# A change to a kernel

A Trainium2 kernel in raw Bass. Each change is traced through the code before it is run; then its result is given, and at the end why.

## The inputs

From the reference program:

~~~python
D_MODEL = 2048
BATCH = 1
SEQ = 1024
DEPTH = 1
CHUNK = 64
N_MEM = 256
EPS = 1e-6
ROPE_THETA = 10000.0
A_HEADS = 16
A_KV_HEADS = 2
A_GROUP = A_HEADS // A_KV_HEADS
A_HEAD_DIM = 64
A_WINDOW = 128
A_WIN_CHUNKS = A_WINDOW // CHUNK
A_WIDTH = A_HEADS * A_HEAD_DIM
B_HEADS = 4
B_NOPE = 128
B_ROPE = 64
B_V = 128
B_Q_RANK = 512
B_KV_RANK = 256
B_WIDTH = B_HEADS * B_V
Q_BLOCK = 128
M_HEADS = 4
M_HEAD_DIM = 128
M_WIDTH = M_HEADS * M_HEAD_DIM
MIX_WIDTH = A_WIDTH + B_WIDTH + M_WIDTH
IN_SPLITS = (A_WIDTH, A_KV_HEADS * A_HEAD_DIM, A_KV_HEADS * A_HEAD_DIM, A_WIDTH,
             B_Q_RANK, B_KV_RANK, B_ROPE, B_WIDTH,
             M_WIDTH, M_WIDTH)
IN_WIDTH = sum(IN_SPLITS)
kernel_name = 'hybrid_swa_mla_memxattn_gated_layer'
_drawn_inputs = setup_inputs
def setup_inputs(seed: int = 0) -> dict:
    key = jax.random.key(seed)
    ks = jax.random.split(key, 24)
    def nrm(k, shape, scale):
        return jax.random.normal(k, shape, dtype=jnp.float32) * scale
    def gain(k, shape):
        return 1.0 + 0.02 * jax.random.normal(k, shape, dtype=jnp.float32)
    x = nrm(ks[0], (BATCH, SEQ, D_MODEL), 1.0)
    mem = nrm(ks[1], (BATCH, N_MEM, D_MODEL), 1.0)
    offset = jax.random.randint(ks[2], (BATCH, 1), 0, 16, dtype=jnp.int32) * CHUNK
    positions = (offset + jnp.arange(SEQ, dtype=jnp.int32)[None, :]).astype(jnp.int32)
    return {
        'x': x,
        'mem': mem,
        'positions': positions,
        'g_in': gain(ks[3], (DEPTH, D_MODEL)),
        'w_in': nrm(ks[4], (DEPTH, D_MODEL, IN_WIDTH), D_MODEL ** -0.5),
        'a_g_q': gain(ks[5], (DEPTH, A_HEAD_DIM)),
        'a_g_k': gain(ks[6], (DEPTH, A_HEAD_DIM)),
        'a_sinks': nrm(ks[7], (DEPTH, A_HEADS), 0.5),
        'b_g_cq': gain(ks[8], (DEPTH, B_Q_RANK)),
        'b_w_q_up': nrm(ks[9], (DEPTH, B_Q_RANK, B_HEADS * (B_NOPE + B_ROPE)), B_Q_RANK ** -0.5),
        'b_g_ckv': gain(ks[10], (DEPTH, B_KV_RANK)),
        'b_w_kv_up': nrm(ks[11], (DEPTH, B_KV_RANK, B_HEADS * (B_NOPE + B_V)), B_KV_RANK ** -0.5),
        'b_g_q_nope': gain(ks[12], (DEPTH, B_NOPE)),
        'b_g_q_rope': gain(ks[13], (DEPTH, B_ROPE)),
        'b_g_k_nope': gain(ks[14], (DEPTH, B_NOPE)),
        'b_g_k_rope': gain(ks[15], (DEPTH, B_ROPE)),
        'm_g_mem': gain(ks[16], (DEPTH, D_MODEL)),
        'm_w_kv': nrm(ks[17], (DEPTH, D_MODEL, 2 * M_WIDTH), D_MODEL ** -0.5),
        'm_g_q': gain(ks[18], (DEPTH, M_HEAD_DIM)),
        'm_g_k': gain(ks[19], (DEPTH, M_HEAD_DIM)),
        'w_o': nrm(ks[20], (DEPTH, MIX_WIDTH, D_MODEL), MIX_WIDTH ** -0.5),
    }
def setup_inputs(seed=0):
    import zlib
    import numpy as np
    out = dict(_drawn_inputs(seed))
    spreads = {}
    factors = {'g_in': 8.0,
     'a_g_q': 8.0,
     'a_g_k': 8.0,
     'a_sinks': 8.0,
     'b_g_cq': 8.0,
     'b_g_ckv': 8.0,
     'b_g_q_nope': 8.0,
     'b_g_q_rope': 8.0,
     'b_g_k_nope': 8.0,
     'b_g_k_rope': 8.0,
     'm_g_mem': 8.0,
     'm_g_q': 8.0,
     'm_g_k': 8.0}
    for name, (base, spread) in spreads.items():
        noise = np.random.default_rng([zlib.crc32(name.encode()), seed]).standard_normal(out[name].shape)
        drawn = base * np.exp(spread * noise) if base else spread * noise
        out[name] = __import__('jax').numpy.asarray(drawn.astype(out[name].dtype))
    for name, factor in factors.items():
        out[name] = (out[name] * factor).astype(out[name].dtype)
    return out
~~~

## The kernel

This version passes the check below. Parts that the changes do not touch are left out, as marked.

~~~python
from contextlib import ExitStack
import concourse.bass as bass
import numpy as np
from concourse import mybir
F32 = mybir.dt.float32
F32R = mybir.dt.float32r
I32 = mybir.dt.int32
ALU = mybir.AluOpType
ACT = mybir.ActivationFunctionType
X = mybir.AxisListType.X
XY = mybir.AxisListType.XY
P = 128
D = 2048
SEQ = 1024
KT = D // P
# ... lines 16 to 39 left out
CPG = KT // 2
G_LAST = G_MEM0 - 1
CH_KR = G_LAST * CPG
CH_MEM = G_MEM0 * CPG + 2
CH_OUT = CH_MEM + 2 * CPG
NCH = CH_OUT + (D // HALF) * CPG
# ... lines 46 to 53 left out
        self.engine, self.sem, self.n = engine, sem, 0
# ... lines 55 to 60 left out
    before = [s.n for s in steps]
# ... lines 62 to 71 left out
def first(group):
    return CPG * group + (2 if group == G_LAST else 0)
def below(c, n):
    return c < n if isinstance(c, int) else True
def layer(nc, io):
    with ExitStack() as ctx:
        def sem(name):
            return ctx.enter_context(nc.semaphore(name))
# ... lines 80 to 120 left out
        T = at("T", [P, 8, HALF], F32, RT)
# ... lines 122 to 160 left out
        uq_hi = up_at("uq_hi", [P, 4, 768], F32R)
        uq_raw_at = R1 + 16384 + 12288
        uq_lo = up_at("uq_lo", [P, 4, 768], F32R)
        ukv_hi = up_at("ukv_hi", [P, 2, 1024], F32R)
        ukv_raw_at = R1 + 16384 + 24576 + 8192
        ukv_lo = up_at("ukv_lo", [P, 2, 1024], F32R)
        uq_raw = at("uq_raw", [P, 4, 768], F32, uq_raw_at)
        ukv_raw = at("ukv_raw", [P, 2, 1024], F32, ukv_raw_at)
# ... lines 169 to 191 left out
        ps = ctx.enter_context(nc.psum_tensor("ps", [P, 8, HALF], F32))
        def scratch(name, shape):
            return nc.dram_tensor(name, shape, F32, kind="Internal").ap()
        kv_s = scratch("kv_s", [SEQ, HALF])
        cq_s = scratch("cq_s", [SEQ, BQR])
        aq_s = scratch("aq_s", [SEQ, 2, HALF])
        mq_s = scratch("mq_s", [SEQ, HALF])
        gate_s = scratch("gate_s", [KT, P, SEQ])
        km_s = scratch("km_s", [NMEM, HALF])
        vm_s = scratch("vm_s", [NMEM, HALF])
        row_s = scratch("row_s", [3, SEQ])
        w_loaded = [sem(f"w_loaded{i}") for i in range(RAW)]
        hi_ready, lo_ready, w_used = sem("hi_ready"), sem("lo_ready"), sem("w_used")
        x0_loaded = [sem(f"x0_loaded{i}") for i in range(2)]
        x_loaded = [sem(f"x_loaded{i}") for i in range(KT // 2)]
        h_hi_ready, h_lo_ready = sem("h_hi_ready"), sem("h_lo_ready")
        sq_ready, sq_used, sum_ready = sem("sq_ready"), sem("sq_used"), sem("sum_ready")
        row_stored, col_loaded, col_ready = sem("row_stored"), sem("col_loaded"), sem("col_ready")
        rs_stored, rs_row_loaded = sem("rs_stored"), sem("rs_row_loaded")
        consts_loaded, pool_consts = sem("consts_loaded"), sem("pool_consts")
        angles_ready, trig_ready = sem("angles_ready"), sem("trig_ready")
        acc_done, acc_free, mem_done, mem_free = sem("acc_done"), sem("acc_free"), sem("mem_done"), sem("mem_free")
        t_square, t_ready = sem("t_square"), sem("t_ready")
        t_stored, ms_ready, rr_ready = sem("t_stored"), sem("ms_ready"), sem("rr_ready")
# ... lines 216 to 222 stand in the diff
        uq_loaded, ukv_loaded, up_hi, up_lo = sem("uq_loaded"), sem("ukv_loaded"), sem("up_hi"), sem("up_lo")
        u_loaded = [sem(f"u_loaded{i}") for i in range(2)]
        u_turned, u_chi, u_clo, u_up_q, u_up, u_sq = (
            sem("u_turned"), sem("u_chi"), sem("u_clo"), sem("u_up_q"), sem("u_up"), sem("u_sq"))
        u_q_out, u_kv_out = sem("u_q_out"), sem("u_kv_out")
        u_ms, u_rr, u_done, u_qn, u_kn, u_qr = (
            sem("u_ms"), sem("u_rr"), sem("u_done"), sem("u_qn"), sem("u_kn"), sem("u_qr"))
        u_qn_kept, u_kn_kept, u_qr_kept, qr_copied = (
            sem("u_qn_kept"), sem("u_kn_kept"), sem("u_qr_kept"), sem("qr_copied"))
        class Attention:
            def __init__(self, b):
                self.q_loaded = [sem(f"{b}_q_loaded{i}") for i in range(2)]
                self.gates_loaded = sem(f"{b}_gates_loaded")
                self.turned, self.qT = sem(f"{b}_turned"), sem(f"{b}_qT")
                self.scored, self.max, self.exp = sem(f"{b}_scored"), sem(f"{b}_max"), sem(f"{b}_exp")
                self.p, self.p_turned, self.pT = sem(f"{b}_p"), sem(f"{b}_p_turned"), sem(f"{b}_pT")
                self.pv, self.gated = sem(f"{b}_pv"), sem(f"{b}_gated")
        A, B, M = Attention("a"), Attention("b"), Attention("m")
        a_v_loaded = [sem(f"a_v_loaded{i}") for i in range(2)]
        kn_loaded, kn_turned, kn_kept = sem("kn_loaded"), sem("kn_turned"), sem("kn_kept")
        km_loaded, vm_loaded, km_turned, km_kept = sem("km_loaded"), sem("vm_loaded"), sem("km_turned"), sem("km_kept")
        res_loaded = [sem(f"res_loaded{i}") for i in range(2)]
        out_stored = sem("out_stored")
        N_CONSTS = 4
# ... lines 247 to 253 stand in the diff
        MEM_BANKS = ((3, 4), (5, 6))
        LAST_BANKS = (2, 3, 4, 5, 6, 7, 0, 1)
        BSTEPS = [(h, t) for h in range(BH) for t in range(TT)]
        def rotary_place(t):
            return (2, slice(0, 256)) if t < TT - 3 else (1, slice(256 * (t % 2), 256 * (t % 2) + 256))
        @block.sync
        def _(sp):
            def load_w(n, slot, first=False):
                if not first:
                    sp.wait_ge(hi_ready, n - (RAW - 1))
                    sp.wait_ge(lo_ready, n - (RAW - 1))
                sp.dma_start(w_raw[:, slot, :], io["w"][n]).then_inc(w_loaded[slot], 16)
            def load_x(k2):
                sp.dma_start(x_raw[:, 2 * k2:2 * k2 + 2, :],
                             io["xT"][2 * k2:2 * k2 + 2].rearrange("k p s -> p k s")).then_inc(x_loaded[k2], 16)
            load_w(0, 0, first=True)
            for k in range(2):
                sp.dma_start(x_raw[:, k, :], io["xT"][k]).then_inc(x0_loaded[k], 16)
            load_w(1, 1, first=True)
            load_x(1)
            load_w(2, 2, first=True)
            for k2 in range(2, KT // 2):
                load_x(k2)
            mid = CH_OUT // RAW * RAW
            with sp.Fori(1, mid // RAW) as i:
                for s in range(RAW):
                    load_w(i * RAW + s, s)
            n = mid
            while n < CH_OUT:
                load_w(n, n % RAW)
                n += 1
            sp.wait_ge(w_used, CH_MEM)
            for t in range(TT):
                if t >= 2:
                    sp.wait_ge(u_turned, t - 1)
# ... lines 289 to 295 stand in the diff
            def load_q(c, par):
                wait(sp, A.turned, c - 1)
                sp.dma_start(a_q[:, par, :], aq[bass.ds(c * CHUNK, CHUNK), :]).then_inc(A.q_loaded[par], 16)
            def load_v(c, par):
                wait(sp, A.pv, c - 1)
                row = max(c - 1, 0) if isinstance(c, int) else c - 1
                sp.dma_start(a_v[:, par, :], kv_s[bass.ds(row * CHUNK, P), P:2 * P]).then_inc(a_v_loaded[par], 16)
            def load_a(i):
                for par in range(2):
                    c = i * 2 + par
                    load_v(c, par)
                    if below(c + 4, NCHUNK):
                        load_q(c + 4, par)
                if isinstance(i, int) and i == 0:
                    sp.wait_ge(u_done, TT)
                    sp.dma_start(vM[:], vm_s.rearrange("(t p) n -> p t n", p=P)).then_inc(vm_loaded, 16)
                if isinstance(i, int) and i == 0:
                    sp.wait_ge(u_qr_kept, 2 * TT)
                    for o in range(2):
                        sp.dma_start(q_rope[64 - 64 * o:128 - 64 * o, :, o, :], q_rope[64 * o:64 * o + 64, :, o, :]
                                     ).then_inc(qr_copied, 16)
            load_q(0, 0)
            load_q(1, 1)
            load_q(2, 0)
            load_q(3, 1)
            pipelined(sp, NCHUNK // 2, load_a)
            def load_mq(t, par):
                wait(sp, M.turned, t - 1)
                sp.dma_start(c_q[:, par, :], mq_s[bass.ds(t * P, P), :]).then_inc(M.q_loaded[par], 16)
            sp.wait_ge(A.turned, NCHUNK)
            for t in range(6):
                load_mq(t, t % 2)
            sp.wait_ge(B.p_turned, len(BSTEPS))
# ... lines 329 to 336 left out
            with sp.Fori(n // RAW, NCH // RAW) as i:
# ... lines 338 to 342 left out
        def _(pool):
# ... lines 344 to 350 left out
            pool.dma_start(row_gains[:], io["rows"].to_broadcast([P, row_gains.shape[-1]])).then_inc(consts_loaded, 16)
            pool.dma_start(posi[:], io["positions"]).then_inc(consts_loaded, 16)
            for o in range(2):
                pool.dma_start(sinks[64 * o:64 * o + 64, :], io["sinks"][o:o + 1, :].to_broadcast([64, AJ])
# ... lines 355 to 373 left out
                                ALU.pow).then_inc(rr_ready, 1)
                roots[0] += 1
            pool.wait_ge(sq_used, KT)
            rms_col(0, sumsq[:], SEQ, rs_col)
            pool.dma_start(row_s[2].rearrange("(t p) -> p t", p=P), rs_col[:], allow_slow_non_contiguous=True
                           ).then_inc(rs_stored, 16)
            pool.wait_ge(rs_stored, 16)
            pool.dma_start(rs_row[:], row_s[2:3, :].to_broadcast([P, SEQ])).then_inc(rs_row_loaded, 16)
            rows = lambda a: a.rearrange("(t p) n -> p t n", p=P)
            for post in range(NTOK):
                if post in ROOTS:
                    root(ROOTS[post])
                if post < G_GATE0:
                    dst = {G_KV: kv_s, G_CQ: cq_s, G_AQ0: aq_s[:, 0, :], G_AQ1: aq_s[:, 1, :],
                           G_MQ: mq_s}[post]
                    dst, src = rows(dst), T[:]
                else:
                    j = 4 * (post - G_GATE0)
                    dst = gate_s[j:j + 4].rearrange("c p s -> p c s")
                    src = T[:].rearrange("p (c h) n -> p c (h n)", h=2)
                if post == NTOK - 1:
                    pool.wait_ge(w_used, first(G_LAST) + 2)
                    for q in range(4):
                        pool.dma_start(mem_raw[:, 4 * q:4 * q + 4, :], io["memT"][4 * q:4 * q + 4].rearrange("k p s -> p k s")
# ... lines 398 to 421 stand in the diff
                g.tensor_tensor(rr[:, 0:12], ss[:, 0:12], mhalf[:].to_broadcast([P, 12]), ALU.pow).then_inc(u_rr, 1)
            pool.wait_ge(u_up, TT)
            for i in range(NCHUNK // 2):
                wait(pool, A.gates_loaded, 16 * i)
                wait(pool, A.gated, 2 * i - 4)
                tok = slice(i * P, (i + 1) * P)
                pool.dma_start(mixed[:, 0:AJ, tok], gate_s[0:AJ, :, tok].rearrange("j p s -> p j s")
                               ).then_inc(A.gates_loaded, 16)
            for h in range(BH):
                wait(pool, B.gates_loaded, 16 * h)
                pool.wait_ge(A.gated, NCHUNK - 2 * (BH - h))
                pool.dma_start(mixed[:, AJ + h, :], gate_s[AJ + h]).then_inc(B.gates_loaded, 16)
            for i in range(TT // 2):
                wait(pool, M.gates_loaded, 16 * i)
                pool.wait_ge(B.gated, TT * (i + 1) - 1)
                tok = slice(2 * i * P, 2 * (i + 1) * P)
                pool.dma_start(mixed[:, AJ + BH:KT, tok], gate_s[AJ + BH:KT, :, tok].rearrange("j p s -> p j s")
                               ).then_inc(M.gates_loaded, 16)
            xr = io["x"].rearrange("(t p) n -> p t n", p=P)
            yr = io["y"].rearrange("(t p) n -> p t n", p=P)
            pool.wait_ge(M.gated, TT)
            for og in range(OUT_GROUPS + 2):
                if og >= 2:
                    buf = (S, T)[og % 2]
                    parts = 1 if og - 2 < OUT_GROUPS - 1 else 4
                    for part in range(parts):
                        a, b = TT * part // parts, TT * (part + 1) // parts
                        pool.wait_ge(acc_free, TT * (NTOK + og - 2) + b)
# ... lines 450 to 456 left out
        def gate_sigmoid(act, a, group):
            act.wait_ge(acc_free, TT * (group + 1))
            act.wait_ge(t_stored, 16 * group)
            a.activation(T[:], S[:], ACT.Sigmoid).then_inc(t_square, 1)
        @block.scalar
        def _(act):
            a = nc.scalar
            act.dma_start(cols[:], io["cols"]).then_inc(g_loaded, 16)
            def high(n):
                act.wait_ge(w_loaded[n % RAW], 16 * (n // RAW + 1))
                wait(act, w_used, n - SPLIT + 1)
                a.activation(w_hi[:, n % SPLIT, :], w_raw[:, n % RAW, :], ACT.Copy).then_inc(hi_ready, 1)
# ... lines 469 to 473 left out
            for c in range(CPG):
                high(c)
                for k in X_TILES[c]:
                    act.wait_ge(x_loaded[k // 2] if k >= 2 else x0_loaded[k], 16)
                    a.activation(h_hi[:, k, :], x_raw[:, k, :], ACT.Copy, scale=g_x[:, k:k + 1]).then_inc(h_hi_ready, 1)
# ... lines 479 to 482 left out
            def evacuate(group):
                if group == 0:
                    act.wait_ge(col_ready, 1)
                wait(act, t_ready, group)
                for t in range(TT):
                    if t < TT - 1:
                        act.wait_ge(acc_done, (TT - 1) * group + t + 1)
                    else:
                        act.wait_ge(w_used, CPG * (group + 1))
                    a.activation(S[:, t, :], ps[:, t, :], ACT.Copy, scale=rs_col[:, t:t + 1]).then_inc(acc_free, 1)
                if group == 0:
                    act.wait_ge(sq_used, KT)
                else:
                    act.wait_ge(t_stored, 16 * group)
                act.wait_ge(acc_free, TT * (group + 1))
                a.activation(T[:], S[:], ACT.Square).then_inc(t_square, 1)
            def memory_high(q):
                act.wait_ge(mem_loaded[q], 16)
                for k in range(4 * q, 4 * q + 4):
                    a.activation(m_hi[:, k, :], mem_raw[:, k, :], ACT.Copy, scale=g_mem[:, k:k + 1]
                                 ).then_inc(m_hi_ready, 1)
            def memory_square(t):
                act.wait_ge(mem_nat_loaded, 16)
                a.activation(m_nat[:, t, :], m_nat[:, t, :], ACT.Square, accum_out=ms_col[:, t:t + 1]).then_inc(m_summed, 1)
            for group in range(1, NTOK):
                if group == G_LAST:
                    high(CH_KR)
                    high(CH_KR + 1)
                for c in range(CPG):
                    high(first(group) + c)
                    if c == 0 and group - 1 < G_GATE0:
                        evacuate(group - 1)
                    if c == 0 and group == G_LAST:
                        act.wait_ge(w_used, CH_KR + 2)
                        a.activation(kr_a[:], ps[:, 0:2, :].rearrange("p a n -> p (a n)"), ACT.Copy).then_inc(kr_raw, 1)
                    if c == 1 and group == 1:
                        act.wait_ge(angles_ready, 1)
                        for tile in (sin, cos):
                            a.activation(tile[:], tile[:], ACT.Sin).then_inc(trig_ready, 1)
                    if c == 1 and group - 1 >= G_GATE0:
                        gate_sigmoid(act, a, group - 1)
                    if c >= 4 and group == G_LAST:
# ... lines 525 to 530 stand in the diff
                    act.wait_ge(t_stored, 16 * G_LAST)
                a.activation(T[:, 2 * q:2 * q + 2, :], S[:, 2 * q:2 * q + 2, :], ACT.Sigmoid).then_inc(gate_part, 1)
# ... lines 533 to 538 stand in the diff
                    act.wait_ge(kr_nat, 1)
                    a.activation(kr_c[:], kr_b[:, :, 0, :], ACT.Square).then_inc(kr_sq, 1)
            def up_in(t):
                act.wait_ge(u_turned, t + 1)
                wait(act, u_up, t - 1)
# ... lines 544 to 555 stand in the diff
                                 ).then_inc(mem_free, 1)
                if m == 0:
                    act.wait_ge(mem_free, 2)
                    a.activation(mk_sq[:], S[:, 0:2, :], ACT.Square).then_inc(t_square, 1)
                    for k in range(n + 3, n + 6):
# ... lines 561 to 577 stand in the diff
                             ).then_inc(u_q_out, 1)
                if between:
                    between()
                act.wait_ge(u_up, t + 1)
                a.activation(u_out[:, t % 2, 768:1280], ps[:, 4, :], ACT.Copy).then_inc(u_kv_out, 1)
                a.activation(vB[:, t, :], ps[:, 5, :], ACT.Copy).then_inc(u_kv_out, 1)
            def up_square(t):
                wait(act, u_kn, t - 1)
                act.wait_ge(u_q_out, t + 1)
                act.wait_ge(u_kv_out, 2 * (t + 1))
                a.activation(u_fin[:, t % 2], u_out[:, t % 2], ACT.Square).then_inc(u_sq, 1)
            def up_keep(t):
                act.wait_ge(u_qr, t + 1)
                for o in range(2):
                    rows = slice(64 * o, 64 * o + 64)
                    a.activation(q_rope[rows, :, o, t * P:(t + 1) * P],
                                 ps[rows, rotary_place(t)[0], rotary_place(t)[1]].rearrange("p (h s) -> p h s", h=2), ACT.Copy
                                 ).then_inc(u_qr_kept, 1)
                act.wait_ge(u_qn, t + 1)
                a.activation(qnT[:, :, t * P:(t + 1) * P], ps[:, 6, :].rearrange("p (h s) -> p h s", h=BH), ACT.Copy,
                             scale=g_qn).then_inc(u_qn_kept, 1)
            def keys_kept():
                act.wait_ge(kn_turned, 1)
                a.activation(a_kT[:], ps[:, 0:2, :].rearrange("p a n -> p (a n)"), ACT.Copy).then_inc(kn_kept, 1)
            def memory_keys_kept():
                act.wait_ge(km_turned, 1)
                a.activation(kmT[:].rearrange("p h s -> p (h s)"), ps[:, 0:2, :].rearrange("p a n -> p (a n)"), ACT.Copy
                             ).then_inc(km_kept, 1)
            banks = lambda a, b: ps[:, a:b, :].rearrange("p a n -> p (a n)")
            def turn_q(at_, c, par):
# ... lines 608 to 610 left out
                a.activation(qT[:, par].rearrange("p j s -> p (j s)"), ps[:, 0, :], ACT.Copy).then_inc(at_.qT, 1)
# ... lines 612 to 631 left out
            def keep_pT(at_, c, par):
# ... lines 633 to 636 left out
                a.activation(pT[:, par, 0:width], banks(6, 8)[:, 0:width], ACT.Copy).then_inc(at_.pT, 1)
# ... lines 638 to 682 left out
            def high_mixed(k):
                if k == AJ + BH:
                    act.wait_ge(M.gated, TT)
                a.activation(h_hi[:, k, :], mixed[:, k, :], ACT.Copy).then_inc(h_hi_ready, 1)
            def ahead(c):
                if isinstance(c, int) and TT - 4 <= c < TT - 1:
                    if c == TT - 4:
                        high(CH_OUT)
# ... lines 691 to 693 left out
            for c in range(1, CPG):
                for k in (2 * c, 2 * c + 1):
                    high_mixed(k)
                high(CH_OUT + c)
            for n in range(CH_OUT + CPG, NCH):
                high(n)
        @block.vector
        def _(dve):
# ... lines 702 to 706 left out
            def low(n):
                dve.wait_ge(hi_ready, n + 1)
                wait(dve, w_used, n - SPLIT + 1)
                v.tensor_tensor(w_lo[:, n % SPLIT, :], w_raw[:, n % RAW, :], w_hi[:, n % SPLIT, :].bitcast(F32),
                                ALU.subtract).then_inc(lo_ready, 1)
            dve.wait_ge(g_loaded, 16)
            do(v.memset(sumsq[:], 0.0))
            for c in range(CPG):
                low(c)
                for k in X_TILES[c]:
                    dve.wait_ge(sq_ready, k + 1)
                    dve.wait_ge(h_hi_ready, k + 1)
                    v.scalar_tensor_tensor(out=h_lo[:, k, :], in0=x_raw[:, k, :], scalar=g_x[:, k:k + 1],
                                           in1=h_hi[:, k, :].bitcast(F32), op0=ALU.mult, op1=ALU.subtract
# ... lines 721 to 724 left out
            def angles():
# ... lines 726 to 733 left out
                do(v.tensor_scalar(turns, turns, ROUND, None, ALU.subtract))
                for part in TWO_PI_PARTS:
                    do(v.tensor_scalar(rest, turns, part, None, ALU.mult))
                    do(v.tensor_tensor(sin[:], sin[:], rest, ALU.subtract))
                do(v.tensor_scalar(cos[:], sin[:], TWO_PI / 4, None, ALU.add))
                do(v.tensor_scalar(rest, cos[:], PI_BELOW, TWO_PI, ALU.is_gt, ALU.mult))
                do(v.tensor_tensor(cos[:], cos[:], rest, ALU.subtract))
                do(v.tensor_scalar(cos[:], cos[:], PI_BELOW, -PI_BELOW, ALU.min, ALU.max))
                v.tensor_scalar(sin[:], sin[:], PI_BELOW, -PI_BELOW, ALU.min, ALU.max).then_inc(angles_ready, 1)
            def tables(gain):
                lo, hi = gain[:, 0:32], gain[:, 32:64]
                for k, (f, part) in enumerate(((cos, lo), (sin, hi), (cos, hi), (sin, lo))):
                    steps.did(v.tensor_tensor(tab[:, k], f[:], part.unsqueeze(1).to_broadcast([P, TT, 32]), ALU.mult))
                steps.settle()
            def rotary(src, dst, n, k, tmp):
                x1, x2 = src[:, :, :, 0:32], src[:, :, :, 32:64]
                d1, d2 = dst[:, :, :, 0:32], dst[:, :, :, 32:64]
# ... lines 751 to 755 left out
                elif k == 2:
                    do(v.tensor_tensor(d1, d1, tmp, ALU.subtract))
# ... lines 758 to 780 left out
            def post(group):
# ... lines 782 to 803 left out
                elif group in (G_AQ0, G_AQ1):
# ... lines 805 to 820 left out
                    out.append(lambda: do(v.tensor_tensor(d1, d1, d2, ALU.subtract)))
# ... lines 822 to 843 left out
                out.append(lambda: (finish().then_inc(t_ready, 1), dve.wait_ge(t_ready, group + 1)))
                return out
            def gate_out(group):
                if group == G_GATE0:
                    dve.wait_ge(rs_row_loaded, 16)
                dve.wait_ge(t_ready, group)
                for i, b in enumerate(range(8) if group < G_LAST else LAST_BANKS):
                    if i < 7:
                        dve.wait_ge(acc_done, 7 * group + i + 1)
                    else:
                        dve.wait_ge(w_used, first(group) + CPG)
# ... lines 855 to 858 left out
            def low_kr(n):
                dve.wait_ge(hi_ready, n + 1)
                second = lambda a, slot: a[:, slot, :].rearrange("p (k o d) -> p k o d", o=2, d=BR)[:, :, 1, :]
                v.tensor_tensor(second(w_hi, n % SPLIT), second(w_raw, n % RAW), second(w_hi, n % SPLIT).bitcast(F32),
                                ALU.subtract).then_inc(lo_ready, 1)
            def memory_low(q):
                for k in range(4 * q, 4 * q + 4):
                    dve.wait_ge(m_hi_ready, k + 1)
                    v.scalar_tensor_tensor(out=m_lo[:, k, :], in0=mem_raw[:, k, :], scalar=g_mem[:, k:k + 1],
                                           in1=m_hi[:, k, :].bitcast(F32), op0=ALU.mult, op1=ALU.subtract
                                           ).then_inc(m_lo_ready, 1)
            for group in range(1, NTOK):
                todo = post(group - 1)
                if group == G_LAST:
                    low_kr(CH_KR)
                    gate_out(group - 1)
                    low_kr(CH_KR + 1)
                for c in range(CPG):
                    low(first(group) + c)
                    if c == 0 and G_GATE0 <= group - 1 < G_LAST - 1:
                        gate_out(group - 1)
                    if c >= 1:
                        for step in todo[2 * c - 2:2 * c]:
                            step()
                    if group == G_LAST and c == 3:
                        v.tensor_tensor(stack[:], ident[:, 0:BR], ident[:, BR:2 * BR], ALU.add).then_inc(stacked, 1)
# ... lines 885 to 890 stand in the diff
                return v.tensor_tensor(T[:, part, :], T[:, part, :], S[:, part, :], ALU.mult)
            low(CH_MEM)
            gate_out(G_LAST)
            for c in range(1, CPG):
                low(CH_MEM + c)
                if c == 2:
                    dve.wait_ge(kr_back, 1)
                    v.tensor_tensor(kr_b[:, :, 0, :], ps[:, 2, :].rearrange("p (t d) -> p t d", t=TT),
                                    rs_col[:].unsqueeze(2).to_broadcast([P, TT, BR]), ALU.mult).then_inc(kr_nat, 1)
                if c == 4:
                    tables(g_kr)
                if c == 3:
# ... lines 903 to 911 stand in the diff
                                       rr[:, 0:8].unsqueeze(2).to_broadcast([P, TT, BR]), ALU.mult))
                if c in (6, 7):
                    for k in range(3 * c - 18, 3 * c - 15):
                        rotary(kr_b[:], kr_d[:, :, 0:1, :], 1, k, kr_t[:])
            n = CH_MEM + CPG
            low(n)
            v.tensor_copy(kr_d[:, :, 1:2, :], kr_d[:, :, 0:1, :]).then_inc(kr_norm, 1)
            low(n + 1)
            def up_in(t):
                dve.wait_ge(u_chi, t + 1)
                v.tensor_tensor(c_lo[:, t % 2].rearrange("p k s -> p (k s)"),
# ... lines 923 to 929 stand in the diff
            mean_squares([(mk_sq[:].rearrange("p t (h d) -> p (t h) d", d=MD), 0, 8, MD)])
            low(n + 4)
            rooted()
            do(v.tensor_tensor(heads(S), heads(S), rr[:, 0:8].unsqueeze(2).to_broadcast([P, 8, MD]), ALU.mult))
# ... lines 934 to 948 stand in the diff
                rope, nope = u_fin[:, t % 2, 0:256], u_fin[:, t % 2, 256:1280]
                dve.wait_ge(u_sq, t + 1)
                wait(dve, u_rr, t)
                steps.did(v.tensor_reduce(ss[:, 0:8], nope.rearrange("p (h d) -> p h d", d=BN), X, ALU.add))
                steps.did(v.tensor_reduce(ss[:, 8:12], rope.rearrange("p (h d) -> p h d", d=BR), X, ALU.add))
                steps.settle()
                steps.did(v.tensor_scalar(ss[:, 0:8], ss[:, 0:8], 1.0 / BN, EPS, ALU.mult, ALU.add))
                steps.settle()
                v.tensor_scalar(ss[:, 8:12], ss[:, 8:12], 1.0 / BR, EPS, ALU.mult, ALU.add).then_inc(u_ms, 1)
            def up_norm(t):
                nope = lambda a: a[:, t % 2, 256:1280].rearrange("p (h d) -> p h d", d=BN)
                rope = lambda a: a[:, t % 2, 0:256].rearrange("p (h d) -> p h d", d=BR)
                dve.wait_ge(u_rr, t + 1)
                steps.did(v.tensor_tensor(rope(u_out), rope(u_out), rr[:, 8:12].unsqueeze(2).to_broadcast([P, 4, BR]),
                                          ALU.mult))
                steps.did(v.tensor_tensor(nope(u_fin), nope(u_out), rr[:, 0:8].unsqueeze(2).to_broadcast([P, 8, BN]),
                                          ALU.mult))
                steps.settle()
                x1, x2 = rope(u_out)[:, :, 0:32], rope(u_out)[:, :, 32:64]
                d1, d2 = rope(u_fin)[:, :, 0:32], rope(u_fin)[:, :, 32:64]
                table = lambda i: tab[:, i, t, :].unsqueeze(1).to_broadcast([P, BH, 32])
                steps.did(v.tensor_tensor(d1, x1, table(0), ALU.mult))
                steps.did(v.tensor_tensor(u_tmp[:, 0], x2, table(1), ALU.mult))
                steps.did(v.tensor_tensor(d2, x2, table(2), ALU.mult))
                steps.did(v.tensor_tensor(u_tmp[:, 1], x1, table(3), ALU.mult))
                steps.settle()
                steps.did(v.tensor_tensor(d1, d1, u_tmp[:, 0], ALU.subtract))
# ... lines 976 to 981 left out
            def maximum(at_, c, par, first=False):
                dve.wait_ge(at_.scored, c + 1)
                if at_ is A:
                    ins = a_maxima(par, first)
# ... lines 986 to 1022 left out
            def a_maxima(par, first=False):
                sc = ps[:, 2 + 2 * par:4 + 2 * par, :].rearrange("p a (g k) -> p (a g) k", k=P)
                if first:
# ... lines 1026 to 1028 left out
                steps.did(v.tensor_tensor(st[:, par, 4, :], sinks[:], st[:, par, 0, :], ALU.subtract))
# ... lines 1030 to 1066 left out
            maximum(A, 0, 0, first=True)
# ... lines 1068 to 1083 left out
            def low_mixed(k):
                dve.wait_ge(h_hi_ready, KT + k + 1)
                v.tensor_tensor(h_lo[:, k, :], mixed[:, k, :], h_hi[:, k, :].bitcast(F32), ALU.subtract
# ... lines 1087 to 1096 left out
            def add_residual(og):
                buf = (S, T)[og % 2]
                dve.wait_ge(res_loaded[og % 2], 16 * (og // 2 + 1))
                for t in range(TT):
                    if t < TT - 1:
                        dve.wait_ge(acc_done, (TT - 1) * (NTOK + og) + t + 1)
                    else:
                        dve.wait_ge(w_used, CH_OUT + CPG * (og + 1))
                    v.tensor_tensor(buf[:, t, :], ps[:, t, :], buf[:, t, :], ALU.add).then_inc(acc_free, 1)
            for c in range(1, CPG):
# ... lines 1107 to 1109 left out
            for n in range(CH_OUT + CPG, NCH):
                low(n)
                if (n - CH_OUT) % CPG == 0:
                    add_residual((n - CH_OUT) // CPG - 1)
            add_residual(OUT_GROUPS - 1)
        @block.tensor
        def _(pe):
# ... lines 1117 to 1121 left out
            def token_group(g, n0, tok_parts=None, gates=False, slot0=0, banks=tuple(range(8))):
                for c in range(CPG):
# ... lines 1124 to 1147 left out
                    ins.then_inc(w_used, 1)
            token_group(0, 0, tok_parts=0)
            with pe.Fori(1, G_GATE0) as g:
                token_group(g, g * CPG)
            with pe.Fori(G_GATE0, G_LAST) as g:
                token_group(g, g * CPG, gates=True)
            pe.wait_ge(acc_free, 8 * (G_LAST - 1) + 2)
            for k in range(KT):
                n, w = CH_KR + k // CPG, slice(k % CPG * P, (k % CPG + 1) * P)
                if k % CPG == 0:
# ... lines 1158 to 1164 left out
                if k % CPG == CPG - 1:
                    ins.then_inc(w_used, 1)
            token_group(G_LAST, first(G_LAST), gates=True, slot0=first(G_LAST) % SPLIT, banks=LAST_BANKS)
# ... lines 1168 to 1174 left out
            for m in range(2):
                for c in range(CPG):
                    n = CH_MEM + CPG * m + c
                    pe.wait_ge(lo_ready, n + 1)
                    for kk in range(2):
# ... lines 1180 to 1182 left out
                        for t in range(2):
                            if k == 0:
                                pe.wait_ge(acc_free, 8 * G_LAST + 3 if m == 0 else 8 * NTOK)
                            tok, w = slice(t * P, (t + 1) * P), slice(kk * HALF, (kk + 1) * HALF)
                            ins = three(ps[:, MEM_BANKS[m][t], :], m_hi[:, k, tok], m_lo[:, k, tok], w_hi[:, n % SPLIT, w],
                                        w_lo[:, n % SPLIT, w], k == 0, k == KT - 1)
                            if k == KT - 1 and t == 0:
                                ins.then_inc(mem_done, 1)
                    ins.then_inc(w_used, 1)
                    if (m, c) == (0, 1):
                        pe.wait_ge(pool_consts, 1)
                        pe.wait_ge(kr_raw, 1)
                        pe.wait_ge(stacked, 1)
                        for t in range(TT):
                            ins = mm(ps[:, 2, t * BR:(t + 1) * BR], kr_a[:, t * P:(t + 1) * P], stack[:], start=True,
                                     stop=True)
                        ins.then_inc(kr_back, 1)
                    if (m, c) == (1, 6):
                        up_in(0)
                    if (m, c) == (1, 3):
                        pe.wait_ge(kr_norm, 1)
                        pe.wait_ge(mem_free, 2)
                        for t in range(TT):
                            ins = turn(ps[:, 3 + t // 4, t % 4 * P:(t % 4 + 1) * P],
                                       kr_d[:, t].rearrange("p a d -> p (a d)"), ident[:])
                        ins.then_inc(kr_turned, 1)
            def up(t, between=None):
                hi, lo = c_hi[:, t % 2], c_lo[:, t % 2]
# ... lines 1211 to 1217 stand in the diff
                for k in range(4):
                    for out, a, b in ((ps[:, 3, :], 0, 512), (ps[:, 2, 256:512], 512, 768)):
                        ins = three(out, hi[:, k, :], lo[:, k, :], uq_hi[:, k, a:b], uq_lo[:, k, a:b], k == 0, k == 3)
                ins.then_inc(u_up_q, 1)
                if between:
                    between()
                wait(pe, u_kv_out, 2 * t)
                for k in range(2):
                    for bank, a, b in ((4, 0, 512), (5, 512, 1024)):
                        ins = three(ps[:, bank, :], hi[:, 4 + k, :], lo[:, 4 + k, :], ukv_hi[:, k, a:b],
                                    ukv_lo[:, k, a:b], k == 0, k == 1)
                ins.then_inc(u_up, 1)
            def up_back(t):
                bank, cols = rotary_place(t)
                rotary = ps[:, bank, cols]
                fin = u_fin[:, t % 2]
                pe.wait_ge(u_done, t + 1)
                wait(pe, u_qr_kept, 2 * t)
                wait(pe, u_q_out, min(t + 3, TT))
                for h in range(2):
                    ins = turn(rotary[:, h * P:(h + 1) * P], fin[:, h * P:(h + 1) * P], ident[:])
                ins.then_inc(u_qr, 1)
                wait(pe, u_qn_kept, t)
                for h in range(BH):
# ... lines 1242 to 1415 left out
            token_group(NTOK, CH_OUT, tok_parts=KT, slot0=CH_OUT % SPLIT)
            with pe.Fori(1, OUT_GROUPS) as og:
                token_group(og + NTOK, og * CPG + CH_OUT, slot0=CH_OUT % SPLIT)
def kernel(x, mem, positions, g_in, w_in, a_g_q, a_g_k, a_sinks, b_g_cq, b_w_q_up, b_g_ckv, b_w_kv_up, b_g_q_nope,
# ... lines 1420 to 1431 left out
    def chunks(a):
        a = a.reshape(CPG, 2, P, -1, HALF)
# ... lines 1434 to 1436 left out
    stream = np.concatenate([
        front[:CH_KR],
        np.concatenate([kr, kr], 1).reshape(2, CPG, P, P).transpose(0, 2, 1, 3).reshape(2, P, CPG * P),
# ... lines 1440 to 1448 left out
    arrays = {
        "w": stream, "xT": tiles(x0.T), "memT": tiles(mem0.T), "mem": tiles(mem0), "x": x0,
        "w_q_up": tiles(q_up), "w_kv_up": tiles(kv_up),
# ... lines 1452 to 1460 left out
    sent, io = {}, {}
    for name, a in arrays.items():
        a = np.ascontiguousarray(a)
        sent[f"in_{name}"] = a
        io[name] = nc.dram_tensor(f"in_{name}", a.shape, mybir.dt.from_np(a.dtype), kind="ExternalInput").ap()
    io["y"] = nc.dram_tensor("out_y", (SEQ, D), F32, kind="ExternalOutput").ap()
    layer(nc, io)
    r = run_bass_kernel_spmd(nc, [sent], core_ids=[0])
    return r.results[0]["out_y"].reshape(1, SEQ, D)
~~~

## The check

Each version is built for the chip and then run in the instruction-level simulator with its race detector on. The run must end, and the outputs must be finite and agree with the reference within bounds. A version can fail by a data race, a semaphore race, a deadlock, NaN or inf, wrong values, a read of memory that it has not written, or a refusal by the build. The simulator fills memory that was never written with NaN and refuses most reads of bytes that still belong to an earlier tile.

## Change 1, to the kernel above

~~~diff
--- before.py
+++ after.py
@@ -216,7 +216,8 @@
         dve_sem, pool_sem = sem("dve_steps"), sem("pool_steps")
         mem_loaded = [sem(f"mem_loaded{i}") for i in range(4)]
         m_hi_ready, m_lo_ready, m_summed = sem("m_hi_ready"), sem("m_lo_ready"), sem("m_summed")
-        mem_nat_loaded, gate_part = sem("mem_nat_loaded"), sem("gate_part")
+        mem_nat_loaded, gate_part, gate_done = sem("mem_nat_loaded"), sem("gate_part"), sem("gate_done")
+        last_stored = sem("last_stored")
         g_loaded, stacked = sem("g_loaded"), sem("stacked")
         kr_raw, kr_back, kr_nat, kr_sq, kr_norm, kr_turned, kr_kept = (
             sem("kr_raw"), sem("kr_back"), sem("kr_nat"), sem("kr_sq"), sem("kr_norm"), sem("kr_turned"), sem("kr_kept"))
@@ -247,7 +248,6 @@
         block = ctx.enter_context(nc.Block())
         NTOK = G_MEM0
         POST_MEM = NTOK
-        NPOST = NTOK + 2
         ROOTS = {G_KV: 24, G_CQ: 8, G_AQ0: 64, G_AQ1: 64, G_MQ: 32}
         OUT_GROUPS = D // HALF
         X_TILES = ((0, 1), (2, 3), (4, 5, 6), (7, 8, 9), (10, 11, 12), (13, 14, 15), (), ())
@@ -289,7 +289,8 @@
                 sp.dma_start(u_in[:, t % 2, 0:BQR], cq_s[t * P:(t + 1) * P, :]).then_inc(u_loaded[t % 2], 16)
                 sp.dma_start(u_in[:, t % 2, BQR:], kv_s[t * P:(t + 1) * P, 256:]).then_inc(u_loaded[t % 2], 16)
             sp.wait_ge(w_used, CH_OUT)
-            sp.wait_ge(t_stored, 16 * NPOST)
+            sp.wait_ge(last_stored, 64)
+            sp.wait_ge(t_stored, 16 * (NTOK + 1))
             sp.dma_start(a_kn[:], kv_s[:, 0:P].rearrange("(t p) n -> p t n", p=P)).then_inc(kn_loaded, 16)
             sp.dma_start(c_km[:], km_s.rearrange("(t p) n -> p t n", p=P)).then_inc(km_loaded, 16)
             aq = aq_s.rearrange("s a n -> s (a n)")
@@ -398,24 +399,25 @@
                                        ).then_inc(mem_loaded[q], 16)
                     pool.wait_ge(w_used, first(G_LAST) + 4)
                     pool.dma_start(m_nat[:], io["mem"].rearrange("t p n -> p t n")).then_inc(mem_nat_loaded, 16)
+                    pool.wait_ge(w_used, first(G_LAST) + 5)
+                    pool.dma_start(uq_raw[:], io["w_q_up"].rearrange("k p n -> p k n")).then_inc(uq_loaded, 16)
+                    pool.wait_ge(w_used, first(G_LAST) + 7)
+                    pool.dma_start(ukv_raw[:], io["w_kv_up"].rearrange("k p n -> p k n")).then_inc(ukv_loaded, 16)
                     pool.wait_ge(m_summed, 2)
                     steps.did(g.tensor_scalar(ms_col[:], ms_col[:], 1.0 / D, EPS, ALU.mult, ALU.add))
                     steps.settle()
                     g.tensor_tensor(ms_col[:], ms_col[:], mhalf[:].to_broadcast([P, 2]), ALU.pow).then_inc(col_ready, 1)
                     root(8)
-                pool.wait_ge(t_ready, post + 1)
-                pool.dma_start(dst, src).then_inc(t_stored, 16)
-            pool.wait_ge(w_used, CH_MEM)
-            for q in range(2):
-                pool.wait_ge(w_used, CH_MEM + CPG - 1 + q)
-                pool.dma_start(uq_raw[:, 2 * q:2 * q + 2, :], io["w_q_up"][2 * q:2 * q + 2].rearrange("k p n -> p k n")
-                               ).then_inc(uq_loaded, 16)
+                if post < NTOK - 1:
+                    pool.wait_ge(t_ready, post + 1)
+                    pool.dma_start(dst, src).then_inc(t_stored, 16)
+                else:
+                    for q in range(4):
+                        pool.wait_ge(gate_done, q + 1)
+                        pool.dma_start(dst[:, q, :], src[:, q, :]).then_inc(last_stored, 16)
             root(8)
-            for q in range(2):
-                pool.wait_ge(w_used, CH_MEM + CPG + 2 + q)
-                pool.dma_start(ukv_raw[:, q, :], io["w_kv_up"][q]).then_inc(ukv_loaded, 16)
             for m in range(2):
-                pool.wait_ge(t_ready, POST_MEM + m + 1)
+                pool.wait_ge(t_ready, POST_MEM + m)
                 pool.dma_start(rows(km_s if m == 0 else vm_s), mk_out[:] if m == 0 else T[:, 0:2, :]).then_inc(t_stored, 16)
             for t in range(TT):
                 pool.wait_ge(u_ms, t + 1)
@@ -525,6 +527,14 @@
                         memory_high(c - 4)
                     if c >= 6 and group == G_LAST:
                         memory_square(c - 6)
+            def up_high(part):
+                if part < 2:
+                    act.wait_ge(uq_loaded, 16)
+                    hi, raw = uq_hi[:, 2 * part:2 * part + 2, :], uq_raw[:, 2 * part:2 * part + 2, :]
+                else:
+                    act.wait_ge(ukv_loaded, 16)
+                    hi, raw = ukv_hi[:, part - 2, :], ukv_raw[:, part - 2, :]
+                a.activation(hi, raw, ACT.Copy).then_inc(up_hi, 1)
             def gate_sigmoid_part(q):
                 if q == 0:
                     act.wait_ge(acc_free, TT * NTOK)
@@ -533,6 +543,8 @@
             high(CH_MEM)
             for c in range(1, CPG):
                 high(CH_MEM + c)
+                if c >= 5:
+                    up_high(c - 5)
                 if c <= 4:
                     gate_sigmoid_part(c - 1)
                 if c == 3:
@@ -544,12 +556,14 @@
                 a.activation(c_hi[:, t % 2].rearrange("p k s -> p (k s)"),
                              ps[:, 0:2, :].rearrange("p a n -> p (a n)")[:, 0:768], ACT.Copy).then_inc(u_chi, 1)
             n = CH_MEM + CPG
-            for k in range(n, n + 3):
+            high(n)
+            up_high(3)
+            for k in range(n + 1, n + 3):
                 high(k)
             for m in range(2):
                 if m == 0:
                     act.wait_ge(col_ready, 2)
-                act.wait_ge(t_ready, NTOK + m)
+                act.wait_ge(gate_done, 4) if m == 0 else act.wait_ge(t_ready, NTOK)
                 for t in range(2):
                     act.wait_ge(mem_done, m + 1) if t == 0 else act.wait_ge(w_used, CH_MEM + CPG * (m + 1))
                     a.activation(S[:, t, :], ps[:, MEM_BANKS[m][t], :], ACT.Copy, scale=ms_col[:, t:t + 1]
@@ -561,17 +575,13 @@
                         high(k)
                     act.wait_ge(kr_turned, 1)
                     a.activation(krT[:], ps[:, 3:5, :].rearrange("p a n -> p (a n)"), ACT.Copy).then_inc(kr_kept, 1)
-                    act.wait_ge(uq_loaded, 32)
-                    a.activation(uq_hi[:], uq_raw[:], ACT.Copy).then_inc(up_hi, 1)
                     high(n + 6)
-                    act.wait_ge(ukv_loaded, 32)
-                    a.activation(ukv_hi[:], ukv_raw[:], ACT.Copy).then_inc(up_hi, 1)
                     high(n + 7)
                     up_in(0)
             def up_out(t, between=None):
                 if t == 0:
                     act.wait_ge(t_ready, NTOK)
-                    act.wait_ge(t_stored, 16 * NTOK)
+                    act.wait_ge(last_stored, 64)
                 act.wait_ge(u_up_q, t + 1)
                 wait(act, u_done, t - 1)
                 a.activation(u_out[:, t % 2, 0:768], ps[:, 2:4, :].rearrange("p a n -> p (a n)")[:, 256:1024], ACT.Copy
@@ -885,6 +895,13 @@
                     if group == G_LAST and c >= 4:
                         memory_low(c - 4)
                 assert len(todo) <= 2 * (CPG - 1)
+            def up_low(part):
+                dve.wait_ge(up_hi, part + 1)
+                if part < 2:
+                    lo, raw, hi = (u[:, 2 * part:2 * part + 2, :] for u in (uq_lo, uq_raw, uq_hi))
+                else:
+                    lo, raw, hi = (u[:, part - 2, :] for u in (ukv_lo, ukv_raw, ukv_hi))
+                v.tensor_tensor(lo, raw, hi.bitcast(F32), ALU.subtract).then_inc(up_lo, 1)
             def gate_part_out(q):
                 dve.wait_ge(gate_part, q + 1)
                 part = slice(2 * q, 2 * q + 2)
@@ -903,9 +920,7 @@
                     dve.wait_ge(kr_sq, 1)
                     mean_squares([(kr_c[:], 0, 8, BR)])
                 if c in (2, 3, 5, 6):
-                    ins = gate_part_out((2, 3, 5, 6).index(c))
-                    if c == 6:
-                        ins.then_inc(t_ready, 1)
+                    gate_part_out((2, 3, 5, 6).index(c)).then_inc(gate_done, 1)
                 if c == 5:
                     rooted()
                     do(v.tensor_tensor(kr_b[:, :, 0, :], kr_b[:, :, 0, :],
@@ -923,7 +938,9 @@
                                 ps[:, 0:2, :].rearrange("p a n -> p (a n)")[:, 0:768],
                                 c_hi[:, t % 2].rearrange("p k s -> p (k s)").bitcast(F32), ALU.subtract
                                 ).then_inc(u_clo, 1)
+            up_low(0)
             low(n + 2)
+            up_low(1)
             low(n + 3)
             heads = lambda a: a[:, 0:2, :].rearrange("p t (h d) -> p (t h) d", d=MD)
             dve.wait_ge(t_square, NTOK)
@@ -934,15 +951,14 @@
             v.tensor_tensor(mk_out[:].rearrange("p t (h d) -> p (t h) d", d=MD), heads(S), g_mk.unsqueeze(1).to_broadcast([P, 8, MD]), ALU.mult
                             ).then_inc(t_ready, 1)
             low(n + 5)
+            up_low(2)
             low(n + 6)
-            dve.wait_ge(up_hi, 1)
-            v.tensor_tensor(uq_lo[:], uq_raw[:], uq_hi[:].bitcast(F32), ALU.subtract).then_inc(up_lo, 1)
+            up_low(3)
             low(n + 7)
             up_in(0)
-            dve.wait_ge(up_hi, 2)
-            v.tensor_tensor(ukv_lo[:], ukv_raw[:], ukv_hi[:].bitcast(F32), ALU.subtract).then_inc(up_lo, 1)
             dve.wait_ge(mem_free, 4)
-            dve.wait_ge(t_stored, 16 * (NTOK + 1))
+            dve.wait_ge(last_stored, 64)
+            dve.wait_ge(t_stored, 16 * NTOK)
             v.tensor_copy(T[:, 0:2, :], S[:, 0:2, :]).then_inc(t_ready, 1)
             tables(g_qr)
             def up_squares(t):
@@ -1211,7 +1227,7 @@
                 pe.wait_ge(u_clo, t + 1)
                 if t == 0:
                     pe.wait_ge(kr_kept, 1)
-                    pe.wait_ge(up_lo, 2)
+                    pe.wait_ge(up_lo, 4)
                     pe.wait_ge(mem_free, 4)
                 wait(pe, u_q_out, t)
                 wait(pe, u_qr_kept, 2 * (t - 2))
~~~

### Trace

1. Hunks in order.
- Semaphores `gate_done` and `last_stored` are added.
- `NPOST` is removed.
- Sync waits `last_stored` 64 and `t_stored` 16*(NTOK+1).
- Pool loads `uq_raw` and `ukv_raw` inside post NTOK-1, at `w_used` first(G_LAST)+5 and +7. It stores the last gate post in four quarters and waits `t_ready` POST_MEM+m for the memory stores.
- Scalar gains `up_high(0..3)`. Its `t_ready`/`t_stored` waits are renumbered.
- Vector gains `up_low(0..3)`. `gate_part_out` now increments `gate_done` each time.
- PE waits `up_lo` 4.

2. Count of `t_ready`. Posts 0..NTOK-2 give NTOK-1 through `finish().then_inc(t_ready, 1)`. The old increment at c == 6 is gone, so `mk_out` makes NTOK and the copy into T makes NTOK+1. Pool waits `POST_MEM + m`, which is NTOK and then NTOK+1. Scalar at m=1 waits NTOK, meaning `mk_out` has been made from S before S is overwritten. At m=0 it waits `gate_done` 4, after the last read of S in `gate_part_out`. `gate_out(G_LAST)` waits `t_ready` G_LAST = NTOK-1, which is reached. The numbering is consistent.

3. Count of `t_stored`. Posts 0..NTOK-2 give 16*(NTOK-1). The `km_s` store brings 16*NTOK and the `vm_s` store 16*(NTOK+1). Sync's final value is exactly reachable. Vector's `t_stored` 16*NTOK before writing T[:, 0:2] needs the `km_s` store, which needs only `t_ready` NTOK, already given. Could the `vm_s` store fill that count early? It waits `t_ready` NTOK+1, which follows the Vector wait, so no.

4. `last_stored` takes four DMAs of 16. DMAs in flight together on one semaphore make intermediate values meaningless, as the Trainium skill's DMA page says, but every printed waiter asks for the full 64. Quarter q reads `src[:, q, :]`, i.e. T slots 2q and 2q+1, after `gate_done` q+1. The product writes `slice(2 * q, 2 * q + 2)`, the same slots. Destination and source are both [128, 1024].

5. Is T or gate DRAM reused before the quarters land? Scalar's `up_out(0)` waits `last_stored` 64, as does Vector before its `tensor_copy` into T. The later read of `gate_s` by Pool comes after `pool.wait_ge(u_up, TT)`. For the last trips PE's `up(t)` waits `u_q_out`, produced after Scalar's `last_stored` wait. That chain orders the read.

6. In-place layout. `uq_raw_at` is R1+16384+12288. With `up_at` placing in sequence, `uq_hi` takes 12288 bytes from R1+16384, so `uq_lo` begins where `uq_raw` does. `ukv_hi` then takes 8192, and `ukv_lo` sits on `ukv_raw`. `up_low(part)` therefore overwrites the raw part. It waits `up_hi` part+1, and `up_high(part)` is that part's only other reader. `up_high(1)` reads k 2..3 while `up_low(0)` writes k 0..1, which are disjoint bytes. Parts 2 and 3 split ukv k 0 and 1 the same way. PE's `up_lo` 4 covers all.

7. The moved loads: who else owns those bytes at first(G_LAST)+5? The definition of R1 is left out. If R1 starts a 16-slot token operand of 4096 bytes per k, `uq_raw` spans 28672..40960, slots 7..9. Chunk c of a token group consumes k = 2c and 2c+1, so chunk 4 frees k 9 and `w_used` is first+5. `ukv_raw` spans 49152..57344, slots 12..13, freed after chunk 6, which is first+7. Both thresholds fit exactly. `first()` includes the two rotary-key chunks, matching how PE increments `w_used`.

8. The `hi` halves would be slots 4..6 and 10..11. `up_high(0)` runs after `high(CH_MEM + 5)` and after `uq_loaded`. `up_high(2)` and `up_high(3)`, writing slots 10..11, wait `ukv_loaded`, hence `w_used` first+7. All are freed.

9. Could memory buffers overlap? `m_nat` is loaded at first+4 and squared in place at c = 6 and 7, while the `uq_raw` load is now issued before `m_summed`. Its address is left out. If it were R1+16384, 16 KiB would reach 32768 and collide with `uq_raw` at 28672. The threshold first+4 fits slots 4..7 of either token operand, so the printed lines do not place it under R1. `m_hi` and `m_lo` live through CH_MEM+2*CPG, whereas the old loads began at CH_MEM+7, so they are probably outside this region. `kr_d` is read by PE at (1, 3), after chunk CH_MEM+11, while the old ukv loads began at +10, so it is outside as well. Only `m_nat` remains open.

10. Deadlock over the moved waits. Pool at first+5 has already issued `mem_raw` and `m_nat`. PE chunk 4 needs `low(first+4)`. Scalar's `high` precedes its `memory_high` at c=4, whose load is issued. Chunk 6 needs `high(first+6)`, which precedes `memory_square(0)`. Pool at first+7 therefore blocks nothing that PE needs. `m_summed` 2 follows at c=7.

11. Next, Pool's `root(8)` needs Vector's `mean_squares` at c=3, which precedes `gate_part_out(1)`. `gate_done` 3 and 4 come at c=5 and 6; `rooted()` at c=5 needs only the first root, which Pool executes before waiting on the quarters. The second `root(8)` follows in the same order as Vector's memory statistics.

12. The `up_*` order. Scalar emits `up_high` 0..2 at c = 5..7 and 3 after `high(n)`. Vector reaches `up_low(0)` after `low(n + 1)`. Scalar's `high(n + 1)` needs only earlier `w_used`, and Vector's `low(n)` needs only `hi_ready`. `up_low(3)` stands before `low(n + 7)`, its source long done. `up_in(0)` on PE is after m=1 chunk 6, which `low(n + 6)` supplies. No cycle appears.

13. Operands: the fp32r writes and the bitcast subtracts keep the old form in slices. Another use of `NPOST` could stand only in left-out lines; the printed ones replace it.

14. Forecast: semaphore totals, quarter stores and in-place splits close. The riskiest access is the early DMA into `uq_raw`, closed against PE by `pool.wait_ge(w_used, first(G_LAST) + 5)` under the layout the thresholds imply. Overlap with `m_nat` is the residual risk and would be a data race. A pass is expected.

Verdict before the run: it passes the check (chance of passing: 77 in 100).

### Result

The version passed the check. It also gave the right result on a Trainium2 chip.

## Why change 1 passed

A near version failed with a semaphore race:

~~~text
SemaphoreRace: Activation (I-1023) waits for semaphore $136 t_stored >= 192, which can be met by Pool (I-420) (incremented it to 144), Pool (I-422) (incremented it to 160), Pool (I-424) (incremented it to 176), Pool (I-426) (incremented it to 192) and also by Pool (I-422) (incremented it to 160), Pool (I-424) (incremented it to 176), Pool (I-426) (incremented it to 192), Pool (I-430) (incremented it to 208): on hardware the wait may pass after either.
~~~

From that version to this one:

~~~diff
--- before.py
+++ after.py
@@ -218,4 +218,5 @@
         m_hi_ready, m_lo_ready, m_summed = sem("m_hi_ready"), sem("m_lo_ready"), sem("m_summed")
         mem_nat_loaded, gate_part, gate_done = sem("mem_nat_loaded"), sem("gate_part"), sem("gate_done")
+        last_stored = sem("last_stored")
         g_loaded, stacked = sem("g_loaded"), sem("stacked")
         kr_raw, kr_back, kr_nat, kr_sq, kr_norm, kr_turned, kr_kept = (
@@ -248,5 +249,4 @@
         NTOK = G_MEM0
         POST_MEM = NTOK
-        NPOST = NTOK + 5
         ROOTS = {G_KV: 24, G_CQ: 8, G_AQ0: 64, G_AQ1: 64, G_MQ: 32}
         OUT_GROUPS = D // HALF
@@ -290,5 +290,6 @@
                 sp.dma_start(u_in[:, t % 2, BQR:], kv_s[t * P:(t + 1) * P, 256:]).then_inc(u_loaded[t % 2], 16)
             sp.wait_ge(w_used, CH_OUT)
-            sp.wait_ge(t_stored, 16 * NPOST)
+            sp.wait_ge(last_stored, 64)
+            sp.wait_ge(t_stored, 16 * (NTOK + 1))
             sp.dma_start(a_kn[:], kv_s[:, 0:P].rearrange("(t p) n -> p t n", p=P)).then_inc(kn_loaded, 16)
             sp.dma_start(c_km[:], km_s.rearrange("(t p) n -> p t n", p=P)).then_inc(km_loaded, 16)
@@ -414,5 +415,5 @@
                     for q in range(4):
                         pool.wait_ge(gate_done, q + 1)
-                        pool.dma_start(dst[:, q, :], src[:, q, :]).then_inc(t_stored, 16)
+                        pool.dma_start(dst[:, q, :], src[:, q, :]).then_inc(last_stored, 16)
             root(8)
             for m in range(2):
@@ -581,5 +582,5 @@
                 if t == 0:
                     act.wait_ge(t_ready, NTOK)
-                    act.wait_ge(t_stored, 16 * (NTOK + 3))
+                    act.wait_ge(last_stored, 64)
                 act.wait_ge(u_up_q, t + 1)
                 wait(act, u_done, t - 1)
@@ -957,5 +958,6 @@
             up_in(0)
             dve.wait_ge(mem_free, 4)
-            dve.wait_ge(t_stored, 16 * (NTOK + 4))
+            dve.wait_ge(last_stored, 64)
+            dve.wait_ge(t_stored, 16 * NTOK)
             v.tensor_copy(T[:, 0:2, :], S[:, 0:2, :]).then_inc(t_ready, 1)
             tables(g_qr)
~~~

The easiest place to break was the wait in `up_out(0)` for the last gate post's stores. Pool issues four quarter stores, then the `km_s` store once `t_ready` reaches `POST_MEM`. Scalar's preceding wait asks for the same `t_ready`, NTOK, so the `km_s` store can be in flight when Scalar waits.

The near version counted all of these on `t_stored`. Its wait `16 * (NTOK + 3)` is the message's 192, so NTOK is 9. Posts 0 to 7 give 128, and the quarters give 144, 160, 176 and 192. The message lets Pool I-430, at 208, stand in for I-420, at 144. By these counts I-430 is the `km_s` store and I-420 the first quarter. The wait could then pass with that quarter unfinished.

Here the quarters use `.then_inc(last_stored, 16)` and Scalar uses `act.wait_ge(last_stored, 64)`. Four increments make exactly 64, and no other printed line raises that semaphore. Vector's `t_stored` wait, 16 * NTOK = 144, is 128 plus `km_s`; the `vm_s` store cannot fill it, because it needs the `t_ready` increment issued after that wait.

The deciding rule is in the message, and the Trainium skill's DMA page agrees: DMAs in flight on one semaphore can fill each other's count.

The trace in hindsight. Steps 3 and 4 hold the deciding checks: no later store can fill Vector's count, and every printed waiter asks for the full 64. The trace did not name the `km_s` store as the danger to a shared count, and step 14 ranked the early `uq_raw` load first.

False details:
- Step 3, "needs only `t_ready` NTOK": on Pool the `km_s` store also stands behind `gate_done` 1 to 4 and `root(8)`.
- Step 12, "needs only earlier `w_used`": `high` also waits `w_loaded`.
- Step 12, "`low(n)` needs only `hi_ready`": it also waits `w_used`.
- Step 1, "are renumbered": Scalar's `t_stored` wait is replaced by `last_stored` 64, and its `t_ready` wait at m=0 by `gate_done` 4.
- Step 9, "Only `m_nat` remains open": `mem_raw` and `kr_a` are also read after first(G_LAST)+5 and before the old loads began at CH_MEM+7, and their addresses are left out too.

Steps 6 to 9 rested on left-out addresses and guessed the layout. The pass settles the doubt over `m_nat`, `mem_raw` and `kr_a` for the simulated run, without proving the guessed map.

To carry over. When one store is split into several DMAs, check whether a later DMA on the same semaphore can be issued both before the wait for the pieces passes and before the pieces have completed. If it can, give the pieces their own semaphore and wait for its full count.
